# A change to a kernel

A Trainium2 kernel in raw Bass. Each change is traced through the code before it is run; then its result is given, and at the end why.

## The inputs

From the reference program:

~~~python
D_MODEL = 1024
BATCH = 1
SEQ = 2048
DEPTH = 2
CHUNK = 64
N_A_LAYERS = DEPTH // 2
N_B_LAYERS = DEPTH - N_A_LAYERS
RET_HEADS = 4
RET_QK_DIM = D_MODEL // RET_HEADS
RET_V_DIM = 2 * RET_QK_DIM
RET_WIDTH = RET_HEADS * RET_V_DIM
SWA_HEADS = 16
SWA_KV_HEADS = 2
SWA_GROUP = SWA_HEADS // SWA_KV_HEADS
SWA_HEAD_DIM = 64
SWA_WIDTH = SWA_HEADS * SWA_HEAD_DIM
WINDOW = 128
WINDOW_CHUNKS = WINDOW // CHUNK
ROPE_THETA = 10000.0
EPS = 1e-6
NEG_INF = -1e30
kernel_name = "yoco_retention_swa_sink_hybrid"
_drawn_inputs = setup_inputs
def setup_inputs(seed: int = 0) -> dict:
    key = jax.random.key(seed)
    ks = jax.random.split(key, 12)
    f32 = jnp.float32
    x = jax.random.normal(ks[0], (BATCH, SEQ, D_MODEL), f32)
    ret_norm = 1.0 + 0.02 * jax.random.normal(ks[1], (N_A_LAYERS, D_MODEL), f32)
    ret_w_in = jax.random.normal(ks[2], (N_A_LAYERS, D_MODEL, 2 * D_MODEL + 2 * RET_WIDTH), f32) * D_MODEL ** -0.5
    ret_w_out = jax.random.normal(ks[3], (N_A_LAYERS, RET_WIDTH, D_MODEL), f32) * RET_WIDTH ** -0.5
    kv_norm = 1.0 + 0.02 * jax.random.normal(ks[4], (D_MODEL,), f32)
    w_kv = jax.random.normal(ks[5], (D_MODEL, 2 * SWA_KV_HEADS * SWA_HEAD_DIM), f32) * D_MODEL ** -0.5
    swa_norm = 1.0 + 0.02 * jax.random.normal(ks[6], (N_B_LAYERS, D_MODEL), f32)
    swa_w_in = jax.random.normal(ks[7], (N_B_LAYERS, D_MODEL, 2 * SWA_WIDTH), f32) * D_MODEL ** -0.5
    swa_sinks = 2.0 + jax.random.normal(ks[8], (N_B_LAYERS, SWA_HEADS), f32)
    swa_w_out = jax.random.normal(ks[9], (N_B_LAYERS, SWA_WIDTH, D_MODEL), f32) * SWA_WIDTH ** -0.5
    final_norm = 1.0 + 0.02 * jax.random.normal(ks[10], (D_MODEL,), f32)
    return {"x": x, "ret_norm": ret_norm, "ret_w_in": ret_w_in, "ret_w_out": ret_w_out,
            "kv_norm": kv_norm, "w_kv": w_kv, "swa_norm": swa_norm, "swa_w_in": swa_w_in,
            "swa_sinks": swa_sinks, "swa_w_out": swa_w_out, "final_norm": final_norm}
def setup_inputs(seed=0):
    import zlib
    import numpy as np
    out = dict(_drawn_inputs(seed))
    spreads = {}
    factors = {'kv_norm': 8.0, 'swa_norm': 8.0, 'swa_sinks': 8.0, 'final_norm': 2.923}
    for name, (base, spread) in spreads.items():
        noise = np.random.default_rng([zlib.crc32(name.encode()), seed]).standard_normal(out[name].shape)
        drawn = base * np.exp(spread * noise) if base else spread * noise
        out[name] = __import__('jax').numpy.asarray(drawn.astype(out[name].dtype))
    for name, factor in factors.items():
        out[name] = (out[name] * factor).astype(out[name].dtype)
    return out
~~~

## The kernel

This version passes the check below. Parts that the changes do not touch are left out, as marked.

~~~python
from contextlib import ExitStack
import numpy as np
import concourse.bass as bass
from concourse import mybir
F32 = mybir.dt.float32
F32R = mybir.dt.float32r
I32 = mybir.dt.int32
ALU = mybir.AluOpType
ACT = mybir.ActivationFunctionType
AX_X = mybir.AxisListType.X
P = 128
SEQ, D = 2048, 1024
BT = 512
BLOCKS = SEQ // BT
TT = BT // P
KT = D // P
HEADS, DK, DV = 4, 256, 512
RC = 256
SH, SKV, SD = 16, 2, 64
CH = 64
NCH = BT // CH
EPS = 1e-6
RSQRT_STEPS = 15
NEG = -1e30
CHUNK = 2048
HEAD_CHUNKS = 8
POST_CHUNKS = 14
KV_A, KV_B, Q0, G0, Q1, O0 = 0, 1, 2, 4, 8, 10
class Count:
    def __init__(self, sem, head=0, post=0, unit=1, credit=0):
        self.sem, self.head, self.post = sem, head, post
        self.unit, self.credit = unit, credit
        self.total = HEADS * head + post
class Place:
    def __init__(self, section, b=0, h=None):
        self.section, self.b, self.h = section, b, h
    def __call__(self, c, n):
        if self.section == "start":
            return n * c.unit
        base = c.credit + n
        if self.section == "post":
            base += HEADS * c.head
        assert base > 0
        value = self.b * (c.total * c.unit) + base * c.unit
        if self.section == "head" and c.head:
            value = value + self.h * (c.head * c.unit)
        return value
def build(nc, x, x_t, stream, kv_stream, rope_a, rope_b, mask, ident, ret_cols, gains, sinks, fnorm, out):
    with ExitStack() as ctx:
        def sb(name, shape, dt=F32):
            return ctx.enter_context(nc.sbuf_tensor(name, shape, dt))
        def count(name, **kw):
            return Count(ctx.enter_context(nc.semaphore(name)), **kw)
        ps = ctx.enter_context(nc.psum_tensor("ps", [P, 8, 512], F32))
# ... lines 55 to 101 left out
        vhl = [fr[:, 6144 + i * 2048:6144 + (i + 1) * 2048].rearrange("p (t e) -> p t e", t=TT) for i in range(2)]
        ythl = [fr[:, 6144 + i * 2048:6144 + (i + 1) * 2048].rearrange("p (e t) -> p e t", e=4) for i in range(2)]
        rhl = [fr[:, 10240 + i * 1024:10240 + (i + 1) * 1024].rearrange("p (d e) -> p d e", d=2) for i in range(2)]
        kvx = [fr[:, i * 4096:(i + 1) * 4096].rearrange("p (k t) -> p k t", k=KT) for i in range(2)]
        y2hl = kvx
        pthl = [fr[:, 8192 + i * 1024:8192 + (i + 1) * 1024].rearrange("p (a c) -> p a c", a=2) for i in range(2)]
        ff = sb("ff", [P, 10240])
        rot = ff[:, 0:1024].rearrange("p (d t) -> p d t", d=2)
        sinp = ff[:, 1024:2048].rearrange("p (d t) -> p d t", d=2)
        on = ff[:, 0:2048].rearrange("p (t e) -> p t e", t=TT)
        sg = ff[:, 2048:4096].rearrange("p (t e) -> p t e", t=TT)
        krot = ff[:, 4096:5120].rearrange("p (d t) -> p d t", d=2)
        smask = ff[:, 5120:6144].rearrange("p (c k) -> p c k", c=2)
        qt = ff[:, 0:4096].rearrange("p (i n f c) -> p i n f c", i=2, n=NCH, f=4)
        sgt = ff[:, 4096:8192].rearrange("p (f t) -> p f t", f=KT)
        probs = ff[:, 8192:9216].rearrange("p (a j k) -> p a j k", a=2, j=4)
        rrow = ff[:, 8192:8704]
        rdiag = ff[:, 8704:9216].rearrange("p (t k) -> p t k", t=TT)
        qrot = ff[:, 9216:9728]
        qsin = ff[:, 9728:10240]
        fn = ff[:, 8192:9216]
        xt = ff[:, 0:4096].rearrange("p (k t) -> p k t", k=KT)
        sqacc = ff[:, 8192:8704]
        sqtmp = ff[:, 9216:10240].rearrange("p (a t) -> p a t", a=2)
        squares = ff[:, 0:4096].rearrange("p (t d) -> p t d", t=TT)
        consts = count("consts_loaded")
        inits = count("memory_initialised")
        w_loaded = [count(f"w_loaded{i}", head=4, post=7, unit=16) for i in range(2)]
        w_hi = count("w_hi", head=8, post=14)
        w_split = count("w_split", head=8, post=14, credit=2)
        w_used = count("w_used", head=8, post=14, credit=2)
        ropes_loaded = count("ropes_loaded", post=2, unit=16, credit=2)
        x_loaded = count("x_loaded", post=1, unit=16, credit=1)
        out_stored = count("out_stored", post=4, unit=16, credit=1)
        fn_loaded = count("fn_loaded", post=1, unit=16)
        xt_loaded = [count(f"xt_loaded{i}", post=1, unit=16, credit=1) for i in range(2)]
        sq_done = count("x_squares", post=8, credit=8)
        sq_added = count("x_squares_added", post=7, credit=7)
        ss_mm = count("x_square_sums", post=1, credit=1)
        xms_done = count("x_mean_squares", post=1, credit=1)
        xrstd_done = count("x_inverse_rms", post=1, credit=1)
        xdiag_done = count("x_inverse_rms_spread", post=1, credit=1)
        xrow_mm = count("x_inverse_rms_row", post=1, credit=1)
        xn_done = count("x_normed", post=8, credit=8)
        x_hi = count("x_hi", post=16, credit=8)
        x_lo = count("x_lo", post=16, credit=8)
        sq_sum = count("sq_sum", post=8)
        rsqrt_step = count("rsqrt_step", post=2 * RSQRT_STEPS)
        ht_done = count("h_transposed", post=8)
        kvx_lo = count("kvx_lo", post=8)
        cosb_scaled = count("cosb_scaled", post=1)
        rdiag_done = count("inverse_rms_spread", post=1)
        rrow_mm = count("inverse_rms_row", post=1)
        rrow_done = count("inverse_rms_row_stored", post=1)
        rope_mul = count("rope_products", head=4)
        rope_rot = count("rope_rotated", head=4)
        q_hi = count("q_hi", head=1)
        q_lo = count("q_lo", head=1)
        k_hi = count("k_hi", head=1)
# ... lines 161 to 188 left out
        yt_mm = count("y_transposed", head=4)
        yt_hi = count("yt_hi", head=4)
# ... lines 191 to 233 left out
        INITS, CONSTS = 7, 5
        passed = ctx.enter_context(nc.semaphore("waits_passed"))
        block = ctx.enter_context(nc.Block())
        def chunk_view(c, kt):
            return [w[c % 2][:, :].rearrange("p (k n) -> p k n", k=kt) for w in (whi, wlo)]
        @block.sync
# ... lines 240 to 243 left out
            def load_chunk(at, c, src, width=CHUNK):
                sp.wait_ge(w_split.sem, at(w_split, c - 1))
                sp.dma_start(raw[c % 2][:, 0:width], src).then_inc(w_loaded[c % 2].sem, 16)
# ... lines 247 to 260 left out
        def _(pool):
# ... lines 262 to 267 left out
            for n, c in enumerate(credited):
                pool.memset(junk[:, n:n + 1], 0.0).then_inc(c.sem, c.credit * c.unit)
            pool.memset(junk[:, len(credited):len(credited) + 1], 0.0).then_inc(inits.sem, 1)
            pool.wait_ge(inits.sem, INITS)
            def split_chunk(at, c, width=CHUNK):
                pool.wait_ge(w_loaded[c % 2].sem, at(w_loaded[c % 2], c // 2 + 1))
                pool.wait_ge(w_used.sem, at(w_used, c - 1))
                pool.sem_inc(passed, 1)
                src = raw[c % 2][:, 0:width]
                hi, lo = whi[c % 2][:, 0:width], wlo[c % 2][:, 0:width]
                pool.tensor_scalar(hi, src, 1.0, 1.0, ALU.mult, ALU.mult).then_inc(w_hi.sem, 1)
                pool.wait_ge(w_hi.sem, at(w_hi, c + 1))
                pool.tensor_tensor(lo, src, hi.bitcast(F32), ALU.subtract).then_inc(w_split.sem, 1)
            def x_root(at):
                pool.wait_ge(xms_done.sem, at(xms_done, 1))
                pool.tensor_tensor(xrstd[:, :], xms[:, :], mhalf[:, :], ALU.pow).then_inc(xrstd_done.sem, 1)
# ... lines 284 to 297 left out
        def _(pe):
            def three(dst, lhs, rhs, start, stop):
                pe.matmul(dst, lhs[0], rhs[0], start=start, stop=False)
                pe.matmul(dst, lhs[0], rhs[1], start=False, stop=False)
                return pe.matmul(dst, lhs[1], rhs[0], start=False, stop=stop)
            def over_tokens(t, bank, c, width, xs, first_kt, kts, start, stop):
                w = chunk_view(c, kts)
                for k in range(kts):
                    tok = slice(t * P, (t + 1) * P)
                    mm = three(ps[:, bank, 0:width], [v[:, first_kt + k, tok] for v in xs],
                               [v[:, k, 0:width] for v in w], start and k == 0, stop and k == kts - 1)
                return mm
            def over_features(f, bank, c, xs):
                w = [v[c % 2][:, :].rearrange("p (k n) -> p k n", k=KT) for v in (whi, wlo)]
                for k in range(KT):
                    mm = three(ps[:, bank, :], [v[:, k, f * P:(f + 1) * P] for v in w],
                               [v[:, k, :] for v in xs], k == 0, k == KT - 1)
                return mm
            xs = [xhi, xlo]
            def next_square_sums(at):
                pe.wait_ge(sq_added.sem, at(sq_added, 7))
                for t in range(TT):
                    mm = pe.matmul(ps[:, 0, t:t + 1], sqacc[:, t * P:(t + 1) * P], ones[:, 0:1], start=True, stop=True)
                mm.then_inc(ss_mm.sem, 1)
            def next_rms_row(at):
                pe.wait_ge(xdiag_done.sem, at(xdiag_done, 1))
                for t in range(TT):
                    mm = pe.matmul(ps[:, 0, t * P:(t + 1) * P], rdiag[:, t, :], idt[:, :], start=True, stop=True)
                mm.then_inc(xrow_mm.sem, 1)
            pe.wait_ge(consts.sem, 16 * CONSTS)
            pe.wait_ge(inits.sem, INITS)
            next_square_sums(Place("start"))
            next_rms_row(Place("start"))
            with pe.Fori(0, BLOCKS) as b:
                with pe.Fori(0, HEADS) as h:
                    at = Place("head", b, h)
                    pe.wait_ge(x_lo.sem, at(x_lo, 0))
                    pe.wait_ge(h_add.sem, at(h_add, -4))
                    pe.wait_ge(h2_add.sem, at(h2_add, -4))
                    for c in (0, 1):
                        pe.wait_ge(w_split.sem, at(w_split, c + 1))
                        for f in range(2):
                            mm = over_features(f, 2 * c + f, c, xs)
                        mm.then_inc(w_used.sem, 1)
                    pe.wait_ge(w_split.sem, at(w_split, 3))
                    for t in range(TT):
                        if t % 2 == 0:
                            pe.wait_ge(rope_mul.sem, at(rope_mul, t + 2))
                        mm = over_tokens(t, t, 2, DV, xs, 0, 4, True, False)
                    mm.then_inc(w_used.sem, 1)
                    pe.wait_ge(rope_rot.sem, at(rope_rot, 4))
                    pe.wait_ge(h_add.sem, at(h_add, 0))
                    pe.wait_ge(h2_add.sem, at(h2_add, 0))
                    for t in range(TT):
                        for d in range(2):
                            n = 2 * t + d
                            tr = pe.transpose(ps[:, 6 + n // 4, (n % 4) * P:(n % 4 + 1) * P],
                                              krot[:, d, t * P:(t + 1) * P], idt[:, :])
# ... lines 356 to 358 left out
                    for c in range(2):
                        for k in range(2):
                            for d in range(2):
                                key, qry = slice((2 * c + k) * P, (2 * c + k + 1) * P), slice(c * RC, (c + 1) * RC)
                                mm = three(ps[:, 4 + c, k * RC:(k + 1) * RC], [v[:, d, key] for v in khl],
                                           [v[:, d, qry] for v in qhl], d == 0, d == 1)
                        mm.then_inc(s_mm.sem, 1)
# ... lines 366 to 369 left out
                    def update(c):
                        for d in range(2):
                            for k in range(2):
                                t = 2 * c + k
                                mm = three(ps[:, 2 * c + d, :], [v[:, t, d * P:(d + 1) * P] for v in kthl],
                                           [v[:, t, :] for v in vhl], k == 0, k == 1)
                        mm.then_inc(u_mm.sem, 1)
                    def cross(t):
                        for d in range(2):
                            mm = three(ps[:, 4 + t, :], [v[:, d, t * P:(t + 1) * P] for v in qhl],
                                       [v[:, d, :] for v in rhl], d == 0, False)
                        return mm
                    def inner(t):
                        c = t // 2
                        for k in range(t % 2 + 1):
                            mm = three(ps[:, 4 + t, :], [v[:, c, k, (t % 2) * P:(t % 2 + 1) * P] for v in shl],
                                       [v[:, 2 * c + k, :] for v in vhl], False, k == t % 2)
                        mm.then_inc(o_mm.sem, 1)
# ... lines 388 to 402 left out
                    def transpose_y(t):
                        pe.wait_ge(y_done.sem, at(y_done, t + 1))
                        for e in range(4):
                            tr = pe.transpose(ps[:, 4 + t, e * P:(e + 1) * P], on[:, t, e * P:(e + 1) * P], idt[:, :])
                        tr.then_inc(yt_mm.sem, 1)
                    for c in (4, 5):
                        pe.wait_ge(w_split.sem, at(w_split, c + 1))
                        for t in range(TT):
                            if c == 4 and t % 2 == 0:
                                pe.wait_ge(a_new.sem, at(a_new, t // 2 + 1))
                            mm = over_tokens(t, t, c, DV, xs, 4 * (c - 4), 4, c == 4, c == 5)
                            if c == 5 and t < 3:
                                mm.then_inc(g_mm.sem, 1)
                            elif t == 3:
                                mm.then_inc(w_used.sem, 1)
                            if c == 5 and t >= 2:
                                transpose_y(t - 2)
                    for n in range(2):
                        pe.wait_ge(w_split.sem, at(w_split, 7 + n))
                        w = chunk_view(6 + n, 4)
                        for t in range(TT):
                            pe.wait_ge(yt_lo.sem, at(yt_lo, t + 1))
                            for e in range(4):
                                mm = three(ps[:, 4 * n + t, :], [v[:, e, t * P:(t + 1) * P] for v in ythl],
                                           [v[:, e, :] for v in w], e == 0, e == 3)
                            mm.then_inc(out_mm.sem if t < 3 else w_used.sem, 1)
                            if n == 0 and t < 2:
                                transpose_y(t + 2)
                at = Place("post", b)
                pe.wait_ge(h_add.sem, at(h_add, -4))
                for k in range(KT):
                    if k == 4:
                        pe.wait_ge(h_add.sem, at(h_add, 0))
                    for t in range(TT):
                        tr = pe.transpose(ps[:, k, t * P:(t + 1) * P], hres[:, t, k * P:(k + 1) * P], idt[:, :])
                    tr.then_inc(ht_done.sem, 1)
                pe.wait_ge(kvx_lo.sem, at(kvx_lo, 4))
                pe.wait_ge(x_lo.sem, at(x_lo, 4))
                for c in (KV_A, KV_B):
                    pe.wait_ge(w_split.sem, at(w_split, c + 1))
                    if c == KV_B:
                        pe.wait_ge(kvx_lo.sem, at(kvx_lo, 8))
                        pe.wait_ge(x_lo.sem, at(x_lo, 8))
                    w = [v[c % 2][:, 0:CHUNK // 2].rearrange("p (k n) -> p k n", k=4) for v in (whi, wlo)]
                    for t in range(TT):
                        for k in range(4):
                            mm = three(ps[:, t, 0:256], [v[:, 4 * c + k, t * P:(t + 1) * P] for v in kvx],
                                       [v[:, k, :] for v in w], c == 0 and k == 0, c == 1 and k == 3)
                        if c == 1 and t < 3:
                            mm.then_inc(kv_mm.sem, 1)
                    mm.then_inc(w_used.sem, 1)
                def query_tile(i, half, t):
                    mm = over_tokens(t, (4 if i == 0 else 0) + t, half, BT, xs, 4 * half, 4, half == 0, half == 1)
                    if half == 1 and t < 3:
                        mm.then_inc(q2_mm.sem, 1)
                    elif t == 3:
                        mm.then_inc(w_used.sem, 1)
                def transpose_q(i, t):
                    pe.wait_ge(q2_rot.sem, at(q2_rot, 2 * (4 * i + t + 1)))
                    for f in range(4):
                        tr = pe.transpose(ps[:, (4 if i == 0 else 0) + t, f * P:(f + 1) * P],
                                          qrot[:, f * P:(f + 1) * P], idt[:, :])
                    tr.then_inc(q2_tr.sem, 1)
# ... lines 466 to 513 left out
                def transpose_p(s):
                    pe.wait_ge(p_done.sem, at(p_done, s + 1))
                    if s >= 1:
                        pe.wait_ge(pt_lo.sem, at(pt_lo, s))
                    for j in range(4):
                        tr = pe.transpose(ps[:, 6, j * P:(j + 1) * P], probs[:, s % 2, j, :], idt[:, :])
                    tr.then_inc(p_tr.sem, 1)
                def values(s):
                    n = s % NCH
                    pe.wait_ge(pt_lo.sem, at(pt_lo, s + 1))
                    if s >= 1:
                        pe.wait_ge(y2.sem, at(y2, 2 * s))
                    if s == 0:
                        pe.wait_ge(v_win.sem, at(v_win, 2))
                    three(ps[:, 7, :], [vwin[:, w, n % 2, n // 2, :] for w in range(2)],
                          [v[:, s % 2, :] for v in pthl], True, True).then_inc(pv.sem, 1)
                def window_out(n, half, t):
                    w = chunk_view(2 * half + n, 4)
                    for k in range(4):
                        mm = three(ps[:, 4 * n + t, :], [v[:, 4 * half + k, t * P:(t + 1) * P] for v in y2hl],
                                   [v[:, k, :] for v in w], half == 0 and k == 0, half == 1 and k == 3)
                    if t == 3:
                        mm.then_inc(w_used.sem, 1)
                    elif half == 1:
                        mm.then_inc(o2_mm.sem, 1)
# ... lines 539 to 582 left out
        def _(act):
            def square_sums(at, first):
                for t in range(TT):
                    if first == 4:
                        act.wait_ge(h2_add.sem, at(h2_add, 5 + t))
                    act.activation(squares[:, t, :], hres[:, t, :], ACT.Square, accum_out=ssq[:, t:t + 1]).then_inc(sq_sum.sem, 1)
            def load_xt(i, blk):
                act.dma_start(xt[:, 4 * i:4 * i + 4, :],
                              x_t[bass.ds(blk * P, P), i * 4 * BT:(i + 1) * 4 * BT].rearrange("p (k t) -> p k t", k=4)
                              ).then_inc(xt_loaded[i].sem, 16)
            def load_ropes(blk):
                act.dma_start(cosa[:, :, :], rope_a[bass.ds(blk * P, P), :].rearrange("p (a t) -> p a t", a=2)).then_inc(ropes_loaded.sem, 16)
                act.dma_start(cosb[:, :, :], rope_b[bass.ds(blk * P, P), :].rearrange("p (a t) -> p a t", a=2)).then_inc(ropes_loaded.sem, 16)
            def load_x(blk):
                act.dma_start(hres[:, :, :], x[bass.ds(blk * BT, BT), :].rearrange("(t p) d -> p t d", p=P)).then_inc(x_loaded.sem, 16)
            def next_squares(at):
                for k in range(KT):
                    if k % 4 == 0:
                        act.wait_ge(xt_loaded[k // 4].sem, at(xt_loaded[k // 4], 1))
                    if k >= 3:
                        act.wait_ge(sq_added.sem, at(sq_added, k - 2))
                    dst = sqacc if k == 0 else sqtmp[:, k % 2, :]
                    act.activation(dst, xt[:, k, :], ACT.Square).then_inc(sq_done.sem, 1)
            def next_hi(at, first):
                for k in range(KT):
                    act.wait_ge(xn_done.sem, at(xn_done, k + 1))
                    act.activation(xhi[:, k, :], xt[:, k, :], ACT.Copy, scale=gain[:, 0, k:k + 1]).then_inc(x_hi.sem, 1)
            load_xt(0, 0)
            load_xt(1, 0)
# ... lines 612 to 617 left out
            with act.Fori(0, BLOCKS) as b:
                with act.Fori(0, HEADS) as h:
# ... lines 620 to 624 left out
                    act.sem_inc(passed, 1)
                    act.activation(rhl[0].rearrange("p d e -> p (d e)"), st, ACT.Copy, scale=col(12)).then_inc(r_hi.sem, 1)
                    act.wait_ge(rope_rot.sem, at(rope_rot, 2))
                    act.activation(qhl[0], rot, ACT.Copy).then_inc(q_hi.sem, 1)
                    act.wait_ge(rope_rot.sem, at(rope_rot, 4))
                    act.activation(khl[0], krot, ACT.Copy).then_inc(k_hi.sem, 1)
                    act.wait_ge(kt_mm.sem, at(kt_mm, 1))
                    act.activation(kthl[0].rearrange("p t d -> p (t d)"), ps[:, 6:8, :].rearrange("p a c -> p (a c)"),
                                   ACT.Copy).then_inc(kt_hi.sem, 1)
                    act.wait_ge(s_mm.sem, at(s_mm, 2))
                    for c in range(2):
                        act.wait_ge(s_masked.sem, at(s_masked, c + 1))
                        act.activation(shl[0][:, c].rearrange("p k q -> p (k q)"), smask[:, c, :], ACT.Copy).then_inc(s_hi.sem, 1)
                    for t in range(TT):
                        if t < 3:
                            act.wait_ge(v_mm.sem, at(v_mm, t + 1))
                        else:
                            act.wait_ge(w_used.sem, at(w_used, 4))
                        act.sem_inc(passed, 1)
                        act.activation(vhl[0][:, t, :], ps[:, t, :], ACT.Copy, scale=col(t)).then_inc(v_hi.sem, 1)
                    act.wait_ge(a_new.sem, at(a_new, 1))
                    act.wait_ge(o_cross.sem, at(o_cross, 1))
                    act.sem_inc(passed, 1)
                    act.activation(rhl[0].rearrange("p d e -> p (d e)"), st, ACT.Copy, scale=col(12)).then_inc(r_hi.sem, 1)
                    act.wait_ge(o_bias.sem, at(o_bias, 1))
                    for t in range(TT):
                        act.activation(on[:, t, :], ps[:, 4 + t, :], ACT.Identity, scale=oscale[:, t:t + 1],
                                       bias=obias[:, t:t + 1]).then_inc(o_norm.sem, 1)
                    for t in range(TT):
                        if t < 3:
                            act.wait_ge(g_mm.sem, at(g_mm, t + 1))
                        else:
                            act.wait_ge(w_used.sem, at(w_used, 6))
                        act.activation(sg[:, t, :], ps[:, t, :], ACT.Silu).then_inc(g_silu.sem, 1)
                    for t in range(TT):
                        act.wait_ge(yt_mm.sem, at(yt_mm, t + 1))
                        act.activation(ythl[0][:, :, t * P:(t + 1) * P], ps[:, 4 + t, :].rearrange("p (e c) -> p e c", e=4),
                                       ACT.Copy).then_inc(yt_hi.sem, 1)
                at = Place("post", b)
                for k in range(KT):
                    act.wait_ge(ht_done.sem, at(ht_done, k + 1))
                    act.activation(kvx[0][:, k, :], ps[:, k, :], ACT.Copy, scale=gain[:, 1, k:k + 1])
                    act.activation(xhi[:, k, :], ps[:, k, :], ACT.Copy, scale=gain[:, 2, k:k + 1]).then_inc(x_hi.sem, 1)
                square_sums(at, 0)
                act.activation(kwin[:, :, 5, :], kwin[:, :, 9, :], ACT.Copy).then_inc(k_carry.sem, 1)
                act.wait_ge(k_parts.sem, at(k_parts, 2))
                act.wait_ge(v_carry.sem, at(v_carry, 1))
                for t in range(TT):
                    act.activation(vwin[:, 0, 1, t, :], ps[:, t, P:2 * P], ACT.Copy, scale=rstd[:, t:t + 1]).then_inc(v2_hi.sem, 1)
                act.wait_ge(k_tr.sem, at(k_tr, 1))
                act.wait_ge(k_carry.sem, at(k_carry, 1))
                for g in range(SKV):
                    rows = slice(g * SD, (g + 1) * SD)
                    for odd in range(2):
                        act.activation(kwin[rows, g, 6 * odd:6 * odd + 4, :],
                                       ps[rows, 0, :].rearrange("p (t o c) -> p t o c", t=TT, o=2)[:, :, odd, :],
                                       ACT.Copy).then_inc(k_win.sem, 1)
                act.wait_ge(rrow_mm.sem, at(rrow_mm, 1))
                act.activation(rrow, ps[:, 1, :], ACT.Copy).then_inc(rrow_done.sem, 1)
                def store_q(i, t):
                    act.wait_ge(q2_tr.sem, at(q2_tr, 4 * i + t + 1))
                    act.activation(qt[:, i, 2 * t:2 * t + 2, :, :],
                                   ps[:, (4 if i == 0 else 0) + t, :].rearrange("p (f n c) -> p n f c", f=4, n=2),
                                   ACT.Copy, scale=SD ** -0.5).then_inc(q2_out.sem, 1)
                for t in range(3):
                    store_q(0, t)
# ... lines 691 to 695 left out
                def split_y(f):
                    act.activation(y2hl[0][:, f, :], sgt[:, f, :], ACT.Copy).then_inc(y2_hi.sem, 1)
                for s in range(18):
                    if s >= 1 and s < 17:
                        act.wait_ge(p_tr.sem, at(p_tr, s))
                        if s >= 3:
                            act.wait_ge(pv.sem, at(pv, s - 2))
                        act.activation(pthl[0][:, (s - 1) % 2, :], ps[:, 6, :], ACT.Copy).then_inc(pt_hi.sem, 1)
                    if s < 16:
                        act.wait_ge(nm_done.sem, at(nm_done, s + 1))
# ... lines 706 to 716 left out
                            act.wait_ge(y2.sem, at(y2, 16))
                        split_y(s - 10)
                    if s == 9:
                        act.wait_ge(qk.sem, at(qk, 8))
                        load_xt(0, b + 1)
                    if s == 16:
                        act.wait_ge(qk.sem, at(qk, 16))
                        load_xt(1, b + 1)
                        act.wait_ge(q2_rot.sem, at(q2_rot, 16))
                        load_ropes(b + 1)
                act.wait_ge(y2.sem, at(y2, 32))
                for f in range(4, 8):
                    split_y(f)
                next_squares(at)
                next_hi(at, 8)
                act.wait_ge(xn_done.sem, at(xn_done, 1))
                act.dma_start(fn[:, :], fnorm.partition_broadcast(P)).then_inc(fn_loaded.sem, 16)
                square_sums(at, 4)
                for t in range(TT):
                    act.wait_ge(fin.sem, at(fin, t + 1))
                    act.dma_start(out[bass.ds(b * BT + t * P, P), :], hres[:, t, :]).then_inc(out_stored.sem, 16)
                act.wait_ge(out_stored.sem, at(out_stored, 4))
                load_x(b + 1)
            act.wait_ge(out_stored.sem, 16 * (1 + 4 * BLOCKS))
            act.wait_ge(x_loaded.sem, 16 * (1 + BLOCKS))
            act.wait_ge(ropes_loaded.sem, 16 * (2 + 2 * BLOCKS))
        @block.vector
        def _(dve):
            def less_hi(dst, src, hi, c):
                return dve.tensor_tensor(dst, src, hi.bitcast(F32), ALU.subtract).then_inc(c.sem, 1)
            def scaled_less_hi(dst, src, scale, hi, c):
                return dve.scalar_tensor_tensor(dst, src, scale, hi.bitcast(F32), ALU.mult, ALU.subtract).then_inc(c.sem, 1)
            def inverse_root(at, n, squares):
                base = n * RSQRT_STEPS
                def step(i, ins):
                    ins.then_inc(rsqrt_step.sem, 1)
                    dve.wait_ge(rsqrt_step.sem, at(rsqrt_step, base + i))
                dve.wait_ge(sq_sum.sem, at(sq_sum, squares))
                step(1, dve.tensor_scalar(ms[:, :], ssq[:, :], 1.0 / D, EPS, ALU.mult, ALU.add))
                step(2, dve.tensor_scalar(nwa[:, :].bitcast(I32), ms[:, :].bitcast(I32), 1, None, ALU.logical_shift_right))
                step(3, dve.tensor_scalar(nwb[:, :].bitcast(I32), nwa[:, :].bitcast(I32), -1.0, float(0x5F3759DF), ALU.mult, ALU.add))
                for i in range(3):
                    src, dst = nwb, rstd if i == 2 else nwb
                    step(4 * i + 4, dve.tensor_tensor(nwa[:, :], src[:, :], src[:, :], ALU.mult))
                    step(4 * i + 5, dve.tensor_tensor(nwa[:, :], nwa[:, :], ms[:, :], ALU.mult))
                    step(4 * i + 6, dve.tensor_scalar(nwa[:, :], nwa[:, :], -0.5, 1.5, ALU.mult, ALU.add))
                    step(4 * i + 7, dve.tensor_tensor(dst[:, :], src[:, :], nwa[:, :], ALU.mult))
            def add_next_squares(at):
                for k in range(1, KT):
                    dve.wait_ge(sq_done.sem, at(sq_done, k + 1))
                    if k > 1:
                        dve.wait_ge(sq_added.sem, at(sq_added, k - 1))
                    dve.tensor_tensor(sqacc, sqacc, sqtmp[:, k % 2, :], ALU.add).then_inc(sq_added.sem, 1)
            def next_mean_square(at):
                dve.wait_ge(ss_mm.sem, at(ss_mm, 1))
                dve.tensor_scalar(xms[:, :], ps[:, 0, 0:4], 1.0 / D, EPS, ALU.mult, ALU.add).then_inc(xms_done.sem, 1)
            def spread(root, c):
                dve.tensor_tensor(rdiag, ones[:, :].unsqueeze(1).broadcast_to([P, TT, P]),
                                  root[:, :].unsqueeze(2).broadcast_to([P, TT, P]), ALU.mult).then_inc(c.sem, 1)
            def spread_next_root(at):
                dve.wait_ge(xrstd_done.sem, at(xrstd_done, 1))
                spread(xrstd, xdiag_done)
            def next_norm(at, k):
                if k == 0:
                    dve.wait_ge(xrow_mm.sem, at(xrow_mm, 1))
                dve.tensor_tensor(xt[:, k, :], xt[:, k, :], ps[:, 0, :], ALU.mult).then_inc(xn_done.sem, 1)
            def next_lo(at, first, k):
                dve.wait_ge(x_hi.sem, at(x_hi, first + k + 1))
                dve.wait_ge(xn_done.sem, at(xn_done, k + 1))
                scaled_less_hi(xlo[:, k, :], xt[:, k, :], gain[:, 0, k:k + 1], xhi[:, k, :], x_lo)
            dve.wait_ge(consts.sem, 16 * CONSTS)
            dve.wait_ge(inits.sem, INITS)
            at = Place("start")
            add_next_squares(at)
            next_mean_square(at)
            spread_next_root(at)
            for k in range(KT):
                next_norm(at, k)
            for k in range(KT):
                next_lo(at, 0, k)
            with dve.Fori(0, BLOCKS) as b:
                with dve.Fori(0, HEADS) as h:
                    at = Place("head", b, h)
                    col = lambda n, m=1: rcol[:, bass.ds(h * 16 + n, m)]
                    st = state[:, bass.ds(h * (2 * DV), 2 * DV)]
                    r_flat = [r.rearrange("p d e -> p (d e)") for r in rhl]
                    dve.wait_ge(r_hi.sem, at(r_hi, 1))
                    scaled_less_hi(r_flat[1], st, col(12), r_flat[0], r_lo)
                    def rope(n, dst):
                        both = [P, 2, BT]
                        dve.tensor_tensor(rot, ps[:, 2 * n:2 * n + 2, :], cosa[:, 0:1, :].broadcast_to(both), ALU.mult).then_inc(rope_mul.sem, 1)
                        dve.tensor_tensor(sinp, ps[:, 2 * n:2 * n + 2, :], cosa[:, 1:2, :].broadcast_to(both), ALU.mult).then_inc(rope_mul.sem, 1)
                        dve.wait_ge(rope_mul.sem, at(rope_mul, 2 * n + 2))
                        dve.tensor_tensor(dst[:, 0, :], rot[:, 0, :], sinp[:, 1, :], ALU.subtract).then_inc(rope_rot.sem, 1)
                        dve.tensor_tensor(dst[:, 1, :], rot[:, 1, :], sinp[:, 0, :], ALU.add).then_inc(rope_rot.sem, 1)
# ... lines 812 to 826 left out
                    for c in range(2):
                        dve.wait_ge(s_mm.sem, at(s_mm, c + 1))
                        dve.tensor_tensor(smask[:, c, :], ps[:, 4 + c, :], tri[:, :], ALU.mult).then_inc(s_masked.sem, 1)
                    for c in range(2):
                        dve.wait_ge(s_masked.sem, at(s_masked, c + 1))
# ... lines 832 to 837 left out
                    def state_update(c):
                        dve.wait_ge(u_mm.sem, at(u_mm, c + 1))
                        dve.wait_ge(r_lo.sem, at(r_lo, c + 1))
                        dve.scalar_tensor_tensor(st, st, col(12), ps[:, 2 * c:2 * c + 2, :].rearrange("p d e -> p (d e)"),
                                                 ALU.mult, ALU.add).then_inc(a_new.sem, 1)
                    def statistics(t):
                        dve.wait_ge(o_mm.sem, at(o_mm, t + 1))
                        dve.bn_stats(bst[:, t, :], ps[:, 4 + t, :]).then_inc(o_stat.sem, 1)
                        dve.wait_ge(o_stat.sem, at(o_stat, t + 1))
                        dve.sem_inc(passed, 1)
                        dve.bn_aggr(mv[:, t, :], bst[:, t, :]).then_inc(o_mv.sem, 1)
# ... lines 849 to 857 left out
                    dve.wait_ge(o_mv.sem, at(o_mv, 4))
                    dve.tensor_tensor(ov[:, :], mv[:, :, 1], col(4, 4), ALU.mult).then_inc(o_var1.sem, 1)
                    dve.wait_ge(o_var1.sem, at(o_var1, 1))
                    dve.tensor_scalar(ov2[:, :], ov[:, :], EPS, None, ALU.add).then_inc(o_var.sem, 1)
                    dve.wait_ge(o_rstd.sem, at(o_rstd, 1))
                    dve.tensor_tensor(oscale[:, :], ors[:, :], col(8, 4), ALU.mult).then_inc(o_scale.sem, 1)
                    dve.wait_ge(o_scale.sem, at(o_scale, 1))
                    dve.scalar_tensor_tensor(obias[:, :], mv[:, :, 0], -1.0, oscale[:, :], ALU.mult, ALU.mult).then_inc(o_bias.sem, 1)
                    def gate_y(t):
                        dve.wait_ge(o_norm.sem, at(o_norm, t + 1))
                        dve.wait_ge(g_silu.sem, at(g_silu, t + 1))
                        dve.tensor_tensor(on[:, t, :], on[:, t, :], sg[:, t, :], ALU.mult).then_inc(y_done.sem, 1)
                    def split_yt(t):
                        dve.wait_ge(yt_hi.sem, at(yt_hi, t + 1))
                        less_hi(ythl[1][:, :, t * P:(t + 1) * P], ps[:, 4 + t, :].rearrange("p (e c) -> p e c", e=4),
                                ythl[0][:, :, t * P:(t + 1) * P], yt_lo)
                    def add_to_h(n, t):
                        if t < 3:
                            dve.wait_ge(out_mm.sem, at(out_mm, 3 * n + t + 1))
                        else:
                            dve.wait_ge(w_used.sem, at(w_used, 7 + n))
                        cols = hres[:, t, n * 512:(n + 1) * 512]
                        dve.tensor_tensor(cols, cols, ps[:, 4 * n + t, :], ALU.add).then_inc(h_add.sem, 1)
                    dve.wait_ge(x_loaded.sem, at(x_loaded, 0))
                    gate_y(0)
                    gate_y(1)
                    gate_y(2)
                    split_yt(0)
                    gate_y(3)
                    split_yt(1)
                    add_to_h(0, 0)
                    split_yt(2)
                    add_to_h(0, 1)
                    split_yt(3)
                    add_to_h(0, 2)
                    add_to_h(0, 3)
                    for t in range(TT):
                        add_to_h(1, t)
                at = Place("post", b)
                dve.tensor_copy(vwin[SD:P, :, 0, 0, :], vwin[SD:P, :, 1, 3, :].bitcast(F32)).then_inc(v_carry.sem, 1)
                for k in range(KT):
                    dve.wait_ge(x_hi.sem, at(x_hi, k + 1))
                    scaled_less_hi(kvx[1][:, k, :], ps[:, k, :], gain[:, 1, k:k + 1], kvx[0][:, k, :], kvx_lo)
                    scaled_less_hi(xlo[:, k, :], ps[:, k, :], gain[:, 2, k:k + 1], xhi[:, k, :], x_lo)
                inverse_root(at, 0, 4)
                tab = cosb[:, :, :].rearrange("p a (t c) -> p a t c", t=TT)
                dve.tensor_tensor(tab, tab, rstd[:, :].unsqueeze(1).unsqueeze(3).broadcast_to([P, 2, TT, 32]),
                                  ALU.mult).then_inc(cosb_scaled.sem, 1)
                spread(rstd, rdiag_done)
                dve.wait_ge(w_used.sem, at(w_used, 2))
                dve.wait_ge(cosb_scaled.sem, at(cosb_scaled, 1))
                for dst, a in ((qrot, 0), (qsin, 1)):
                    dve.tensor_tensor(dst.rearrange("p (t g c) -> p t g c", t=TT, g=4),
                                      ps[:, 0:4, 0:P].rearrange("p t (g c) -> p t g c", g=4),
                                      cosb[:, a, :].rearrange("p (t c) -> p t c", t=TT).unsqueeze(2).broadcast_to([P, TT, 4, 32]),
                                      ALU.mult).then_inc(k_parts.sem, 1)
                dve.wait_ge(k_parts.sem, at(k_parts, 2))
                halves = lambda v, g: v.rearrange("p (g a c) -> p g a c", g=g, a=2)
# ... lines 916 to 924 left out
                def rope_q(i, t):
# ... lines 926 to 940 left out
                    for dst, a in ((r, 0), (q, 1)):
                        dve.tensor_tensor(dst.rearrange("p (g c) -> p g c", c=32), src,
                                          cosb[:, a, t * 32:(t + 1) * 32].unsqueeze(1).broadcast_to([P, 16, 32]),
                                          ALU.mult).then_inc(q2_parts.sem, 1)
                    dve.wait_ge(q2_parts.sem, at(q2_parts, 2 * m + 2))
                    r, q = halves(r, 8), halves(q, 8)
                    dve.tensor_tensor(r[:, :, 0, :], r[:, :, 0, :], q[:, :, 1, :], ALU.subtract).then_inc(q2_rot.sem, 1)
                    dve.tensor_tensor(r[:, :, 1, :], r[:, :, 1, :], q[:, :, 0, :], ALU.add).then_inc(q2_rot.sem, 1)
                def scale_gate(f):
                    if f % 2 == 0:
                        dve.wait_ge(g2_mm.sem, at(g2_mm, f // 2 + 1))
                    else:
                        dve.wait_ge(w_used.sem, at(w_used, G0 + f // 2 + 1))
                    dve.tensor_tensor(sgt[:, f, :], ps[:, f % 4, :], rrow, ALU.mult).then_inc(g2_scaled.sem, 1)
                for t in range(TT):
                    rope_q(0, t)
# ... lines 957 to 959 left out
                def row_max(s):
# ... lines 961 to 973 left out
                    dve.wait_ge(mxs_done.sem, at(mxs_done, s + 1))
                    dve.tensor_scalar(nm[:, s % 2, :], mxs[:, :], -1.0, None, ALU.mult).then_inc(nm_done.sem, 1)
                    dve.tensor_tensor(sd[:, s % 2, :], sink[:, i, :], mxs[:, :], ALU.subtract).then_inc(sd_done.sem, 1)
                def probabilities(s):
                    dve.wait_ge(e_done.sem, at(e_done, s + 1))
                    if s >= 1:
                        dve.wait_ge(p_done.sem, at(p_done, s))
                    dve.tensor_tensor(den[:, :], esum[:, s % 2, :], esk[:, s % 2, :], ALU.add).then_inc(den_done.sem, 1)
                    dve.wait_ge(den_done.sem, at(den_done, s + 1))
                    dve.reciprocal(rinv[:, :], den[:, :]).then_inc(rinv_done.sem, 1)
                    dve.wait_ge(rinv_done.sem, at(rinv_done, s + 1))
                    dve.tensor_tensor(probs[:, s % 2], probs[:, s % 2], rinv[:, :].unsqueeze(2).broadcast_to([P, 4, P]), ALU.mult).then_inc(p_done.sem, 1)
                def gate(s):
                    i, n = divmod(s, NCH)
                    dve.wait_ge(pv.sem, at(pv, s + 1))
                    for g in range(SKV):
                        rows = slice(g * SD, (g + 1) * SD)
                        y = sgt[rows, 4 * i:4 * i + 4, n * CH:(n + 1) * CH].rearrange("p (r f) c -> p r f c", r=2)
                        o = ps[rows, 7, :].rearrange("p (r g f c) -> p r g f c", r=2, g=2, f=2)[:, :, g]
                        dve.tensor_tensor(y, o, y, ALU.mult).then_inc(y2.sem, 1)
                def split_y(f):
                    dve.wait_ge(y2_hi.sem, at(y2_hi, f + 1))
                    less_hi(y2hl[1][:, f, :], sgt[:, f, :], y2hl[0][:, f, :], y2_lo)
# ... lines 997 to 1017 left out
                def add_to_h2(n, t):
                    if t < 3:
                        dve.wait_ge(o2_mm.sem, at(o2_mm, 3 * n + t + 1))
                    else:
                        dve.wait_ge(w_used.sem, at(w_used, O0 + 3 + n))
                    cols = hres[:, t, n * 512:(n + 1) * 512]
                    dve.tensor_tensor(cols, cols, ps[:, 4 * n + t, :], ALU.add).then_inc(h2_add.sem, 1)
# ... lines 1025 to 1040 left out
                for t in range(TT):
                    dve.scalar_tensor_tensor(hres[:, t, :], hres[:, t, :], rstd[:, t:t + 1], fn[:, :],
                                             ALU.mult, ALU.mult).then_inc(fin.sem, 1)
def tables():
    def rope(dim):
        inv = (1.0 / (np.float32(10000.0) ** (np.arange(0, dim, 2, dtype=np.float32) / np.float32(dim)))).astype(np.float32)
        ang = (np.arange(SEQ, dtype=np.float32)[:, None] * inv[None, :]).astype(np.float32)
        return np.cos(ang), np.sin(ang)
# ... lines 1049 to 1095 left out
def kernel(**inputs):
    import concourse.bacc as bacc
    from concourse.bass_utils import run_bass_kernel_spmd as run
    nc = bacc.Bacc("TRN2", target_bir_lowering=False, num_devices=1, dynamic_dma_scratch_size=1024)
    given = {k: np.asarray(v) for k, v in inputs.items()}
    arrays = {k: np.ascontiguousarray(v) for k, v in lay_out(given).items()}
    arrays.update({k: np.ascontiguousarray(v, dtype=np.float32) for k, v in tables().items()})
    aps = {k: nc.dram_tensor(f"in_{k}", list(v.shape), F32, kind="ExternalInput").ap() for k, v in arrays.items()}
    res = nc.dram_tensor("out_0", [SEQ, D], F32, kind="ExternalOutput").ap()
    build(nc, out=res, **aps)
    r = run(nc, [{f"in_{k}": v for k, v in arrays.items()}], core_ids=[0])
    return r.results[0]["out_0"].reshape(1, SEQ, D)
~~~

## The check

Each version is built for the chip and then run in the instruction-level simulator with its race detector on. The run must end, and the outputs must be finite and agree with the reference within bounds. A version can fail by a data race, a semaphore race, a deadlock, NaN or inf, wrong values, a read of memory that it has not written, or a refusal by the build. The simulator fills memory that was never written with NaN and refuses most reads of bytes that still belong to an earlier tile.

## Change 1, to the kernel above

~~~diff
--- before.py
+++ after.py
@@ -119,9 +119,10 @@
         rdiag = ff[:, 8704:9216].rearrange("p (t k) -> p t k", t=TT)
         qrot = ff[:, 9216:9728]
         qsin = ff[:, 9728:10240]
-        fn = ff[:, 8192:9216]
+        fn = ff[:, 9216:10240]
         xt = ff[:, 0:4096].rearrange("p (k t) -> p k t", k=KT)
         sqacc = ff[:, 8192:8704]
+        xrow = sqacc
         sqtmp = ff[:, 9216:10240].rearrange("p (a t) -> p a t", a=2)
         squares = ff[:, 0:4096].rearrange("p (t d) -> p t d", t=TT)
         consts = count("consts_loaded")
@@ -142,6 +143,7 @@
         xrstd_done = count("x_inverse_rms", post=1, credit=1)
         xdiag_done = count("x_inverse_rms_spread", post=1, credit=1)
         xrow_mm = count("x_inverse_rms_row", post=1, credit=1)
+        xrow_done = count("x_inverse_rms_row_stored", post=1, credit=1)
         xn_done = count("x_normed", post=8, credit=8)
         x_hi = count("x_hi", post=16, credit=8)
         x_lo = count("x_lo", post=16, credit=8)
@@ -331,13 +333,18 @@
             with pe.Fori(0, BLOCKS) as b:
                 with pe.Fori(0, HEADS) as h:
                     at = Place("head", b, h)
-                    pe.wait_ge(x_lo.sem, at(x_lo, 0))
                     pe.wait_ge(h_add.sem, at(h_add, -4))
                     pe.wait_ge(h2_add.sem, at(h2_add, -4))
+                    pe.wait_ge(xrow_done.sem, at(xrow_done, 0))
                     for c in (0, 1):
                         pe.wait_ge(w_split.sem, at(w_split, c + 1))
-                        for f in range(2):
-                            mm = over_features(f, 2 * c + f, c, xs)
+                        w = chunk_view(c, KT)
+                        for k in range(KT):
+                            if c == 0:
+                                pe.wait_ge(x_lo.sem, at(x_lo, k + 1 - KT))
+                            for f in range(2):
+                                mm = three(ps[:, 2 * c + f, :], [v[:, k, f * P:(f + 1) * P] for v in w],
+                                           [v[:, k, :] for v in xs], k == 0, k == KT - 1)
                         mm.then_inc(w_used.sem, 1)
                     pe.wait_ge(w_split.sem, at(w_split, 3))
                     for t in range(TT):
@@ -415,8 +422,8 @@
                                 mm.then_inc(g_mm.sem, 1)
                             elif t == 3:
                                 mm.then_inc(w_used.sem, 1)
-                            if c == 5 and t >= 2:
-                                transpose_y(t - 2)
+                            if c == 5 and t >= 1:
+                                transpose_y(t - 1)
                     for n in range(2):
                         pe.wait_ge(w_split.sem, at(w_split, 7 + n))
                         w = chunk_view(6 + n, 4)
@@ -426,8 +433,8 @@
                                 mm = three(ps[:, 4 * n + t, :], [v[:, e, t * P:(t + 1) * P] for v in ythl],
                                            [v[:, e, :] for v in w], e == 0, e == 3)
                             mm.then_inc(out_mm.sem if t < 3 else w_used.sem, 1)
-                            if n == 0 and t < 2:
-                                transpose_y(t + 2)
+                            if n == 0 and t == 0:
+                                transpose_y(3)
                 at = Place("post", b)
                 pe.wait_ge(h_add.sem, at(h_add, -4))
                 for k in range(KT):
@@ -646,6 +653,10 @@
                     act.wait_ge(o_cross.sem, at(o_cross, 1))
                     act.sem_inc(passed, 1)
                     act.activation(rhl[0].rearrange("p d e -> p (d e)"), st, ACT.Copy, scale=col(12)).then_inc(r_hi.sem, 1)
+                    def yt_to_hi(t):
+                        act.wait_ge(yt_mm.sem, at(yt_mm, t + 1))
+                        act.activation(ythl[0][:, :, t * P:(t + 1) * P], ps[:, 4 + t, :].rearrange("p (e c) -> p e c", e=4),
+                                       ACT.Copy).then_inc(yt_hi.sem, 1)
                     act.wait_ge(o_bias.sem, at(o_bias, 1))
                     for t in range(TT):
                         act.activation(on[:, t, :], ps[:, 4 + t, :], ACT.Identity, scale=oscale[:, t:t + 1],
@@ -656,10 +667,9 @@
                         else:
                             act.wait_ge(w_used.sem, at(w_used, 6))
                         act.activation(sg[:, t, :], ps[:, t, :], ACT.Silu).then_inc(g_silu.sem, 1)
-                    for t in range(TT):
-                        act.wait_ge(yt_mm.sem, at(yt_mm, t + 1))
-                        act.activation(ythl[0][:, :, t * P:(t + 1) * P], ps[:, 4 + t, :].rearrange("p (e c) -> p e c", e=4),
-                                       ACT.Copy).then_inc(yt_hi.sem, 1)
+                        if t >= 1:
+                            yt_to_hi(t - 1)
+                    yt_to_hi(3)
                 at = Place("post", b)
                 for k in range(KT):
                     act.wait_ge(ht_done.sem, at(ht_done, k + 1))
@@ -729,7 +739,7 @@
                     split_y(f)
                 next_squares(at)
                 next_hi(at, 8)
-                act.wait_ge(xn_done.sem, at(xn_done, 1))
+                act.wait_ge(sq_added.sem, at(sq_added, 7))
                 act.dma_start(fn[:, :], fnorm.partition_broadcast(P)).then_inc(fn_loaded.sem, 16)
                 square_sums(at, 4)
                 for t in range(TT):
@@ -779,7 +789,9 @@
             def next_norm(at, k):
                 if k == 0:
                     dve.wait_ge(xrow_mm.sem, at(xrow_mm, 1))
-                dve.tensor_tensor(xt[:, k, :], xt[:, k, :], ps[:, 0, :], ALU.mult).then_inc(xn_done.sem, 1)
+                    dve.tensor_copy(xrow, ps[:, 0, :]).then_inc(xrow_done.sem, 1)
+                    dve.wait_ge(xrow_done.sem, at(xrow_done, 1))
+                dve.tensor_tensor(xt[:, k, :], xt[:, k, :], xrow, ALU.mult).then_inc(xn_done.sem, 1)
             def next_lo(at, first, k):
                 dve.wait_ge(x_hi.sem, at(x_hi, first + k + 1))
                 dve.wait_ge(xn_done.sem, at(xn_done, k + 1))
@@ -790,9 +802,10 @@
             add_next_squares(at)
             next_mean_square(at)
             spread_next_root(at)
+            next_norm(at, 0)
             for k in range(KT):
-                next_norm(at, k)
-            for k in range(KT):
+                if k + 1 < KT:
+                    next_norm(at, k + 1)
                 next_lo(at, 0, k)
             with dve.Fori(0, BLOCKS) as b:
                 with dve.Fori(0, HEADS) as h:
@@ -881,14 +894,14 @@
                     dve.wait_ge(x_loaded.sem, at(x_loaded, 0))
                     gate_y(0)
                     gate_y(1)
+                    split_yt(0)
                     gate_y(2)
-                    split_yt(0)
+                    split_yt(1)
                     gate_y(3)
-                    split_yt(1)
+                    split_yt(2)
                     add_to_h(0, 0)
-                    split_yt(2)
+                    split_yt(3)
                     add_to_h(0, 1)
-                    split_yt(3)
                     add_to_h(0, 2)
                     add_to_h(0, 3)
                     for t in range(TT):
~~~

### Trace

1. The hunks in order.
 - `fn` moves from `ff[:, 8192:9216]` to `ff[:, 9216:10240]`; new name `xrow = sqacc` (`ff[:, 8192:8704]`).
 - New semaphore `xrow_done`, post=1, credit=1.
 - PE head start: the wait `x_lo at 0` goes; `xrow_done at 0` is added; chunks 0 and 1 become k-outer, f-inner over banks 0 to 3, with `x_lo at k+1-KT` per k.
 - PE: `transpose_y` is issued at t=1,2,3 of chunk 5 (tiles 0,1,2), tile 3 after out tile 0.
 - ACT: `yt_to_hi` is interleaved with the Silu loop.
 - ACT: the wait before the `fn` DMA becomes `sq_added at 7`.
 - DVE `next_norm`: PSUM bank 0 is copied to `xrow`, then multiplied from SBUF.
 - DVE start: `next_norm` and `next_lo` interleave. The per-block tail lies in left-out lines and is unchanged by the diff.
 - DVE head: `gate_y`/`split_yt`/`add_to_h` reordered.

2. Counts of `xrow_done`. At the start, `Place("start")` gives n*unit = 1; the DVE increments to 1. In block b post, value is b*1 + 1 + 1 = b+2. In head b, `at(xrow_done, 0)`: base = 1+0 = 1, total 1, so b+1; head is 0, so no h term. Block 0 waits 1, block 3 waits 4. The `credited` list, in left-out lines, names semaphores whose credit is not earned by a start section. Does it pick up `xrow_done` as well? `xn_done`, `xrow_mm` and `x_lo` also carry a credit and are earned by the start code, so the list cannot be every count with a credit; the diff does not touch it. It closes as far as printed: the start supplies the one credit.

3. `x_lo` counts: post=16, credit=8. `at(x_lo, k+1-8)` = 16b + 8 + k - 7 = 16b+k+1. Block 0: k=0 waits 1, k=7 waits 8. The assert `base > 0`: 8-7 = 1, valid. Block 1: k=0 waits 17. Block 0 adds 8 start, 8 post (waited by KV chunks as `x_lo at 8`: 16b+16), then 8 next_lo to 24. So 17 is the first next_lo. `next_lo(at, 8, k)` waits `x_hi` so xhi[k] is written as well, and xlo[k] follows it. Both operands of slice k are ordered.

4. What went with the removed `x_lo at 0` wait? It was also the order of PE writes in banks 0 to 3 after DVE reads of bank 0. `next_norm` now reads bank 0 only in the copy, and `xrow_done` increments on its completion; PE waits for that before chunk 0. Banks 0 to 3 from `add_to_h2` are covered by `h2_add at -4`. `h2_add` presumably counts 8 per block, h2 tiles 0 to 3 in banks 0 to 3 for n=0. The -4 wait releases banks 0 to 3; it stays. The start section's `xms` read of bank 0 precedes `xrow_mm` by chain.

5. K-outer accumulation: c=0 alternates banks 0 and 1 with start on k == 0 in each. Each group owns its whole bank, and `first_mm` clears only that bank, so interleaving groups in separate banks is sound by the Trainium skill's PSUM page. `chunk_view(c, KT)` returns `w[c % 2][:, :]` rearranged with k=8, n=256; `f*P` slices fit. The 3 matmuls of k==0: start applies only to the first. Last k: stop only on the third. Within `three`, lhs and rhs have the same shapes as `over_features`. `w_used` increments on the last matmul of c; PE completes in program order.

 For c=1, no x_lo wait is needed, since c=0 reached 8. Does a later head h wait lower values? x_lo has head 0, so values are already met.

6. `xrow` aliases `sqacc` = `ff[8192:8704]`. Readers of sqacc: the DVE adds of `add_next_squares`, which PE waits for with `sq_added` at 7; `next_square_sums` matmuls, ended before `ss_mm`; `next_mean_square`, `xrstd`, `xdiag`, `xrow_mm` chain to the copy. So the sqacc read is over. `rdiag` is 8704:9216, read by PE for `xrow_mm`; disjoint. `rrow` and `probs` share 8192; those belong to earlier post work. `rrow` is read by `scale_gate` on DVE, `probs` by transposes that finished before sqacc was written in the passing code. The next user of 8192:8704 in the following block is `rrow` by ACT: waits `rrow_mm`, far after DVE head work on the same queue. The DVE's last xrow read ends with `xn_done` 8, which ACT waited in `next_hi`. Ordered.

7. `fn` at 9216:10240 overlaps `sqtmp` (written by ACT, read by DVE adds) and `qrot`, `qsin`. The DMA waits `sq_added at 7`: 7b+7+7, so all DVE adds of this block are complete, reading sqtmp k=1..7. ACT's own Squares into sqtmp preceded those adds via `sq_done`. The write is after every sqtmp read. The older `qrot` readers, `transpose_q`, precede sqtmp writing.
 The old place 8192:9216 needed xdiag's reader, hence `xn_done`; the new place does not. When is fn read? `fin` ops on DVE after a `fn_loaded` wait in left-out lines. The next writer of 9216:10240: `qrot` k-part in post b+1 on DVE, same queue as the fin reads, with `fin` waited by ACT. `k_parts` writes qrot on DVE after fin; and many waits between, including h_add chains from `x_loaded`, which follows `out_stored` and `fin`. Ordered.
 Does anything else write there between? In the heads the ff users end at smask 6144. Start section: sqtmp is used before the loop. Closed.

8. Does DVE `next_norm` of the per-block tail deadlock against ACT's order? ACT does `next_squares`, `next_hi` (waits all xn_done 1..8), then fn DMA and `square_sums(at, 4)`. DVE's block order is left out but unchanged; `next_norm(at,k)` only adds a copy, so it waits for nothing new but itself. Square_sums writes `squares` = ff[0:4096], which aliases `xt`. The old ACT code reached it after `next_hi` too; DVE `next_lo` reads xt[:, k, :], and ACT then writes `squares[:, t]`, t covering k slices 2t,2t+1, after waiting `h2_add 5+t`. In the passing code the order is DVE's: if all `next_lo` come before add_to_h2(1,0), then h2_add 5 on the same DVE queue covers them. The diff leaves that order alone.

9. Start order on DVE: `next_norm(0)`, then `next_norm(1)`, `next_lo(0)`, ... `next_lo(7)`. `next_lo(k)` waits `x_hi` k+1, which ACT yields after `xn_done` k+1, already issued. Place "start" gives k+1. No cycle. In-place operand of xrow: the tensor_tensor has both inputs in SBUF at partition 0, legal.

10. Bank hazard in `transpose_y(t)`: writes bank 4+t after `y_done` t+1. Bank 4+t is read by ACT `o_norm`, whose output gate_y consumes. Gate also waits `g_silu t+1`. Trace of dependencies: PE chunk 5, t=1: g_mm for tile 1, then transpose_y(0) waits y_done 1, needing g_silu 1, needing g_mm 1. Done. t=2: g_mm 3, transpose_y(1) waits y_done 2, needing g_silu 2, g_mm 2: issued. DVE order: gate 0, gate 1, split_yt(0), gate 2. Gate 1 needs g_silu 2; ACT order: Silu 0, Silu 1, yt_to_hi(0), Silu 2, yt_to_hi(1), Silu 3, yt_to_hi(2), yt_to_hi(3). g_silu 2 needs g_mm 2. PE transposes tile 0 after g_mm 2. Fine.
 split_yt(0) needs yt_hi 1 from ACT yt_to_hi(0), which needs yt_mm 1. Fine. gate 2 needs Silu 2 after yt_to_hi(0); g_mm 3 issued before transpose_y(1). PE t=3: w_used 6 on that mm, then transpose_y(2) waits y_done 3, from gate 2 after split_yt(0): reached. ACT Silu 3 waits w_used 6 after yt_to_hi(1), which needs yt_mm 2 from transpose_y(1), issued before t=3. PE needs y_done 2 there: gate 1. Fine.
 gate 3 after split_yt(1) (yt_hi 2). PE n=0,t=0: waits yt_lo 1; matmuls to bank 0; out_mm; transpose_y(3) waits y_done 4. ACT yt_to_hi(2) follows Silu 3, so gate 3 is reached, y_done 4. split_yt(2) needs yt_hi 3: yt_mm 3 from transpose_y(2). add_to_h(0,0) needs out_mm 1: issued before transpose_y(3). split_yt(3) needs yt_hi 4. add_to_h(0,1) needs out_mm 2 at t=1, which waits yt_lo 2. No cycle.

11. Aliases in that phase: ythl shares `fr[6144:10240]` with vhl; rhl is 10240 on. `ythl[0]` = 6144:8192 = `vhl[0]`, `ythl[1]` = `vhl[1]`. yt_to_hi(0) overwrites vhl[0] while PE could still read vhl in `inner`: those finish before chunk 5 matmuls, and ACT waits yt_mm, later on PE. vhl DVE readers precede in DVE order and, by v_lo, precede inner. Closed. `on` is ff[0:2048], `sg` 2048:4096: Silu t writes sg[t] only, gate t reads it.
 Bank reads: out tiles n=0 write banks 0 to 3; bank t's Silu read must be over. Tile 0 waits yt_lo 1, which follows yt_hi 1, after Silu 0 and 1. Tile 3 waits yt_lo 4, after Silu 3. Tile 2 waits yt_lo 3 and Silu 2 precedes. n=1 writes bank 4+t: its readers are yt_to_hi(t), split_yt(t), covered by yt_lo t+1, already met in full by tile 3 of n=0.

12. Count maxima: yt_mm, yt_hi, yt_lo, y_done remain four per head in ascending order. `y_done` and yt order stay monotone. h_add stays eight, ascending for n=0 then n=1. The PE's `transpose_y` for 0..3 occurs once each.

13. Semaphore race and waits: `xrow_done` is incremented only by DVE, in order; PE wait b+1 in block b, next increment b+2 happens in post b, after PE's head work via chains. DVE waits its own increment. `sq_added` has the new ACT waiter of 7b+14; further increments come only next block after ACT issues squares. Semaphore total: one more; whether the budget holds cannot be formed since some names are left out, but the printed list runs around a hundred.

14. Forecast: the riskiest new access is PE writing bank 0 while normalisation is still under way; `pe.wait_ge(xrow_done.sem, at(xrow_done, 0))` closes it, and the `x_lo` wait per k orders the operands. The moved `fn` is closed by `sq_added` at 7. The `credited` list and the tail's DVE order rest on unprinted lines. A pass is expected.

Verdict before the run: it passes the check (chance of passing: 82 in 100).

### Result

The version passed the check.

## Why change 1 passed

A near version failed with a data race:

~~~text
PsumBankConflict: PSUM bank conflict (core 0): PE WRITE(ps) and the earlier DVE READ(ps) both use PSUM bank 0, partitions 0-31, and nothing orders them: the earlier instruction is DVE instruction #15 and engine PE is only synchronized with DVE instructions through #12.
Prior Instruction I-3052 : DVE TensorTensor out=[dt.float32@ff_set+1536:[[10240, 128], [1, 512]]] in=[dt.float32@ff_set+1536:[[10240, 128], [1, 512]], dt.float32@ps_set:[[4096, 128], [1, 512]]] op=AluOpType.mult  update:S[x_normed]++1
[cut]
~~~

From that version to this one:

~~~diff
--- before.py
+++ after.py
@@ -120,7 +120,8 @@
         qrot = ff[:, 9216:9728]
         qsin = ff[:, 9728:10240]
-        fn = ff[:, 8192:9216]
+        fn = ff[:, 9216:10240]
         xt = ff[:, 0:4096].rearrange("p (k t) -> p k t", k=KT)
         sqacc = ff[:, 8192:8704]
+        xrow = sqacc
         sqtmp = ff[:, 9216:10240].rearrange("p (a t) -> p a t", a=2)
         squares = ff[:, 0:4096].rearrange("p (t d) -> p t d", t=TT)
@@ -143,4 +144,5 @@
         xdiag_done = count("x_inverse_rms_spread", post=1, credit=1)
         xrow_mm = count("x_inverse_rms_row", post=1, credit=1)
+        xrow_done = count("x_inverse_rms_row_stored", post=1, credit=1)
         xn_done = count("x_normed", post=8, credit=8)
         x_hi = count("x_hi", post=16, credit=8)
@@ -334,4 +336,5 @@
                     pe.wait_ge(h_add.sem, at(h_add, -4))
                     pe.wait_ge(h2_add.sem, at(h2_add, -4))
+                    pe.wait_ge(xrow_done.sem, at(xrow_done, 0))
                     for c in (0, 1):
                         pe.wait_ge(w_split.sem, at(w_split, c + 1))
@@ -737,5 +740,5 @@
                 next_squares(at)
                 next_hi(at, 8)
-                act.wait_ge(xn_done.sem, at(xn_done, 1))
+                act.wait_ge(sq_added.sem, at(sq_added, 7))
                 act.dma_start(fn[:, :], fnorm.partition_broadcast(P)).then_inc(fn_loaded.sem, 16)
                 square_sums(at, 4)
@@ -787,5 +790,7 @@
                 if k == 0:
                     dve.wait_ge(xrow_mm.sem, at(xrow_mm, 1))
-                dve.tensor_tensor(xt[:, k, :], xt[:, k, :], ps[:, 0, :], ALU.mult).then_inc(xn_done.sem, 1)
+                    dve.tensor_copy(xrow, ps[:, 0, :]).then_inc(xrow_done.sem, 1)
+                    dve.wait_ge(xrow_done.sem, at(xrow_done, 1))
+                dve.tensor_tensor(xt[:, k, :], xt[:, k, :], xrow, ALU.mult).then_inc(xn_done.sem, 1)
             def next_lo(at, first, k):
                 dve.wait_ge(x_hi.sem, at(x_hi, first + k + 1))
~~~

The easiest place to break was PSUM bank 0. PE now starts the head's first matmuls as soon as `x_lo` shows slice 0 done, and they write bank 0. In the near version each `next_norm` multiplied by `ps[:, 0, :]`, so the multiplies for later slices still read that bank.

The message names that pair: a PE write and DVE #15, whose `ff` offset 1536 is 3 × 512, so slice 3. Counting the start code (seven adds, the mean square, the spread, then the interleaved norm and lo instructions) gives #12 as `next_lo` of slice 0 and #15 as `next_norm` of slice 3. PE was therefore ordered only through the first `x_lo`.

In this version `dve.tensor_copy(xrow, ps[:, 0, :])` is normalisation's last read of bank 0; the multiplies use SBUF. Its completion raises `xrow_done`, and `pe.wait_ge(xrow_done.sem, at(xrow_done, 0))` asks for b + 1, which the start copy meets in block 0 and the copy in each post section meets for the next block.

The kernel before the change was protected by the full wait `at(x_lo, 0)`. The deciding rule comes from the message, and the Trainium skill's PSUM page agrees: two engines on one bank and quadrant must be ordered.

The trace in hindsight. Steps 4 and 6 decided it: the `xrow_done` wait replaces the bank-0 order lost with the full `x_lo` wait, and `xrow` reuses `sqacc` only after its readers end.

Step 13 is false: "the printed list runs around a hundred". The printed `count` calls make 38 semaphores; `xrow_done` and `passed` bring that to 40, and the rest are left out.

Step 2 (the `credited` list), step 4 (`h2_add` "presumably"), step 6 (`probs` transposes), step 8 (the tail's DVE order) and step 11 (`v_lo`, the calls of `inner`) rest on left-out lines. The pass settles these doubts for the simulator, the semaphore budget included; no chip run is shown.

To carry over. When one wait for all slices is split into a wait per slice, check what else the full wait ordered, above all reads of a PSUM bank that the consumer is about to overwrite.
